# A change to a kernel

A Trainium2 kernel in raw Bass. Each change is traced through the code before it is run; then its result is given, and at the end why.

## The inputs

From the reference program:

~~~python
D_MODEL = 1024
BATCH = 1
SEQ = 1024
DEPTH = 2
N_A_LAYERS = DEPTH // 2
N_B_LAYERS = DEPTH - N_A_LAYERS
CONV_WIDTH = 31
N_HEADS = 8
HEAD_DIM = D_MODEL // N_HEADS // 2
V_DIM = 2 * HEAD_DIM
QK_WIDTH = N_HEADS * 2 * HEAD_DIM
V_WIDTH = N_HEADS * V_DIM
D_FF = -(-(8 * D_MODEL) // (3 * 256)) * 256
Q_BLOCK = 128
EPS = 1e-6
kernel_name = "yoco_conformer_diffattn_alibi"
_drawn_inputs = setup_inputs
def setup_inputs(seed: int = 0) -> dict:
    key = jax.random.key(seed)
    ks = iter(jax.random.split(key, 32))
    f32 = jnp.float32
    def nrm(shape, scale):
        return jax.random.normal(next(ks), shape, f32) * scale
    def gain(shape):
        return 1.0 + nrm(shape, 0.02)
    D = D_MODEL
    return {
        "x": nrm((BATCH, SEQ, D), 1.0),
        "conv_norm_g": gain((N_A_LAYERS, D)),
        "pw1_w": nrm((N_A_LAYERS, D, 2 * D), D ** -0.5),
        "pw1_b": nrm((N_A_LAYERS, 2 * D), 0.02),
        "dw_w": nrm((N_A_LAYERS, CONV_WIDTH, D), CONV_WIDTH ** -0.5),
        "dw_b": nrm((N_A_LAYERS, D), 0.02),
        "conv_ln_g": gain((N_A_LAYERS, D)),
        "conv_ln_b": nrm((N_A_LAYERS, D), 0.02),
        "pw2_w": nrm((N_A_LAYERS, D, D), D ** -0.5),
        "pw2_b": nrm((N_A_LAYERS, D), 0.02),
        "kv_norm_g": gain((D,)),
        "w_k": nrm((D, QK_WIDTH), D ** -0.5),
        "w_v": nrm((D, V_WIDTH), D ** -0.5),
        "attn_norm_g": gain((N_B_LAYERS, D)),
        "w_q": nrm((N_B_LAYERS, D, QK_WIDTH), D ** -0.5),
        "lambda_q1": nrm((N_B_LAYERS, HEAD_DIM), 0.1),
        "lambda_k1": nrm((N_B_LAYERS, HEAD_DIM), 0.1),
        "lambda_q2": nrm((N_B_LAYERS, HEAD_DIM), 0.1),
        "lambda_k2": nrm((N_B_LAYERS, HEAD_DIM), 0.1),
        "subln_g": gain((N_B_LAYERS, V_DIM)),
        "w_o": nrm((N_B_LAYERS, V_WIDTH, D), V_WIDTH ** -0.5),
        "ffn_norm_g": gain((DEPTH, D)),
        "ffn_w1": nrm((DEPTH, D, D_FF), D ** -0.5),
        "ffn_w3": nrm((DEPTH, D, D_FF), D ** -0.5),
        "ffn_w2": nrm((DEPTH, D_FF, D), D_FF ** -0.5),
        "final_norm_g": gain((D,)),
    }
def setup_inputs(seed=0):
    import zlib
    import numpy as np
    out = dict(_drawn_inputs(seed))
    spreads = {}
    factors = {'conv_norm_g': 3.462,
     'pw1_b': 2.898,
     'conv_ln_g': 2.968,
     'conv_ln_b': 3.198,
     'kv_norm_g': 4.477,
     'attn_norm_g': 6.401,
     'lambda_k2': 4.003,
     'subln_g': 6.205,
     'ffn_norm_g': 2.88,
     'final_norm_g': 2.812}
    for name, (base, spread) in spreads.items():
        noise = np.random.default_rng([zlib.crc32(name.encode()), seed]).standard_normal(out[name].shape)
        drawn = base * np.exp(spread * noise) if base else spread * noise
        out[name] = __import__('jax').numpy.asarray(drawn.astype(out[name].dtype))
    for name, factor in factors.items():
        out[name] = (out[name] * factor).astype(out[name].dtype)
    return out
~~~

## The kernel

This version passes the check below. Parts that the changes do not touch are left out, as marked.

~~~python
import math
from contextlib import ExitStack
from dataclasses import dataclass
import concourse.bass as bass
from concourse import mybir
F32 = mybir.dt.float32
F32R = mybir.dt.float32r
F16 = mybir.dt.float16
ALU = mybir.AluOpType
ACT = mybir.ActivationFunctionType
AX_X = mybir.AxisListType.X
P = 128
D = 1024
T = 1024
HT = 512
KC = D // P
# ... lines 17 to 19 left out
CW = 31
PAD = CW - 1
# ... lines 22 to 28 left out
RING = 4
LA, LB = 0, 1
@dataclass(frozen=True)
class Ffn:
    layer: int
    halves: tuple
    sizes: tuple
    block0: int
    result0: int
    hidden0: int
    plain0: int
    added0: int
    scaled: bool
    tail: bool = False
    @property
    def nh(self):
        return len(self.halves)
    def first(self, g):
        return sum(self.sizes[:g])
    def order(self):
        b = self.block0
        for g, size in enumerate(self.sizes):
            for c in range(size):
                for what in ("w1", "w3"):
                    yield g, what, c, b
                    b += 1
            if self.tail and g == len(self.sizes) - 1:
                return
            for n in range(KC):
                yield g, "w2", n, b
                b += 1
    def blocks(self):
        return sum(2 * s + KC for s in self.sizes) - self.tail * KC
    def results(self):
        return self.blocks() * self.nh
    def result(self, b, i):
        return (b - self.block0) * self.nh + i
    def hidden(self, g, c, i):
        return self.hidden0 + (self.first(g) + c) * self.nh + i
    def plain(self, g, c, i):
        return self.plain0 + (self.first(g) + c) * self.nh + i
    def added(self, g, n, i):
        return self.added0 + (g * KC + n) * self.nh + i
    def last_added(self, n, i):
# ... lines 73 to 79 stand in the diff
WO0 = ATT0 + 3 * HEADS
F1 = Ffn(1, (LA, LB), (4,), WO0 + KC + 1, F0B.result0 + F0B.results(), 2 * FC, FC, 6 * KC, False, True)
TAIL = F1.block0 + F1.blocks()
BLOCKS = TAIL
# ... lines 84 to 87 left out
USLOTS = 8
# ... lines 89 to 100 left out
DOWN_ADDS = (each(("sum", (0, 0))), each(("product", (0, 0))),
# ... lines 102 to 114 left out
def ring_load(d):
    p, k = divmod(d, PAIRS)
    return list(RINGED).index(p) * PAIRS + k
LOAD_STEPS = [d for d in range(STEPS_D) if d // PAIRS != D_S3]
LOAD_SEMS = 8
def loads_through(d):
    g = LOAD_STEPS.index(d)
# ... lines 122 to 128 left out
def adds_through(p, n=None):
    before = sum(len(a) for a in DOWN_ADDS[:p])
    if n is None:
        return before + len(DOWN_ADDS[p])
# ... lines 133 to 140 stand in the diff
    return (4, 0, 4, 0, 4, 0, 2, 6)[i]
Y_BLOCKS = (4, 5, 6, 7, 0, 1, 2, 3)
# ... lines 143 to 155 stand in the diff
        return F0A.result0 + F0A.results() + b - PW2B + 1
    if b < ATT0:
        return F0B.result0 + b - F0B.block0 + 1
    return F1.result0 + 2 * (b - F1.block0 + 1)
SUM_LN_A, SUM_F0A, SUM_LN_B, SUM_F0B, SUM_ATT_A, SUM_ATT_B, SUM_F1 = range(7)
ADDED_UP = (SUM_LN_A, SUM_F0A, SUM_LN_B, SUM_F0B, SUM_ATT_A, SUM_ATT_B, SUM_F1)
SUM_MATMULS = (1, 1, 1, 1, 1, 1, 2)
def square(v, k, hf=0):
# ... lines 164 to 166 left out
def squares_added(v, k, hf=0):
    return ADDED_UP.index(v) * (KC - 1) + (k if v < SUM_F1 else 2 * k - 1 + hf)
Y_TURN_AT = {(D_22, 5): 0, (D_22, 6): 1, (D_22, 9): 2, (D_22, 10): 3}
def y_behind(d):
    return Y_TURN_AT.get((d // PAIRS, d % PAIRS)) if d >= 0 else None
# ... lines 172 to 231 left out
    for k, hf in OPERAND_AT.get((h, i), ()):
# ... lines 233 to 242 left out
    bank, before, idle, holder = {}, {}, [0, 1, 6], {0: None, 1: None, 6: None}
# ... lines 244 to 261 left out
KB = 1024
X_AT = 0
S_AT = 32 * KB
G_AT = S_AT + 64 * KB
RAW_AT = G_AT + 48 * KB
W_AT = RAW_AT + 8 * KB
RSTD_AT = W_AT + 32 * KB
R_AT = RSTD_AT + 4 * KB
SMALL_AT = R_AT + 18 * KB
UP = PAD + HT
def trunk(nc, a, out):
    with ExitStack() as ctx:
# ... lines 274 to 280 left out
        Sh = at("Sh", [P, 2, KC, HT], F32R, S_AT)
        Sl = at("Sl", [P, 2, KC, HT], F32R, S_AT + 32 * KB)
# ... lines 283 to 294 left out
        sq = at("sq", [P, 2, HT], F32, G_AT + 41 * KB)
# ... lines 296 to 298 left out
        upB = at("upB", [P, KC, UP], F32, R_AT)
# ... lines 300 to 340 left out
        Wh = [at(f"Wh{r}", [P, KC, P], F32R, W_AT + r * 8 * KB) for r in range(RING)]
        Wl = [at(f"Wl{r}", [P, KC, P], F32R, W_AT + r * 8 * KB + 4 * KB) for r in range(RING)]
        rstd = at("rstd", [P, 2, HT], F32, RSTD_AT)
        vS = at("vS", [P, T], F32, R_AT)
        bias = at("bias", [P, T], F16, R_AT + 4 * KB)
# ... lines 346 to 368 left out
        ps = nc.alloc_psum_tensor("ps", [P, 8, HT], F32)
        def col(name, k=0):
            return vec[:, bass.ds(VECS[name][0] + k, 1)]
# ... lines 372 to 402 left out
        mm = sem("mm")
# ... lines 404 to 406 left out
        acc_ok = sem("acc_ok")
# ... lines 408 to 410 left out
        sig_ok = sem("sig_ok")
        u_ok = sem("u_ok")
        zero_ok = sem("zero_ok")
        pad_ok = sem("pad_ok")
        conv_s = sem("conv_s")
        diag_ok = sem("diag_ok")
        tap_mm = sem("tap_mm")
        cpe_ok = sem("cpe_ok")
# ... lines 419 to 502 left out
        SLOT = {Q_R: 0, K_R: 1, V_R: 3}
# ... lines 504 to 510 left out
        def down_size(b):
            for f in (F0A, F0B, F1):
                if f.block0 <= b < f.block0 + f.blocks():
                    for g, what, c, at_b in f.order():
                        if at_b == b and what == "w2":
# ... lines 516 to 524 stand in the diff
            else:
                engine.wait_ge(d_step, d + 1 - d // PAIRS)
        def tiles(u):
# ... lines 528 to 534 left out
        def loaded(engine, d):
            engine.wait_ge(dw_in[LOAD_STEPS.index(d) % LOAD_SEMS], 16 * loads_through(d))
        def hidden_chunk(d):
            if from_tiles(d):
                return gtile[HIDDEN_SUM[d // PAIRS]][d % PAIRS][:, :]
            return graw[HIDDEN_LOADS.index(d) % GRING][:, :]
        @block.sync
        def _(sp):
# ... lines 543 to 552 left out
            def load(b, src):
                if b >= 2:
                    sp.wait_ge(w_lo, b - 1)
                sp.dma_start(raw[b % 2][:, 0:src.shape[1], :], src).then_inc(raw_in[b % 2], 16)
            pw1 = a["pw1_w"][0].rearrange("(k p) n -> p k n", p=P)
            pw2 = a["pw2_w"][0].rearrange("(k p) n -> p k n", p=P)
            def cols(w, n):
                return w[:, :, n * P:(n + 1) * P]
# ... lines 561 to 583 left out
            def up_load_first(u):
                if u:
                    sp.wait_ge(u_sum, 4 * u)
                else:
                    sp.wait_ge(w_lo, TAIL)
# ... lines 589 to 602 left out
            def sum_store(u, n):
                sp.wait_ge(t_sum, 4 * (u // 2) + (T_3, T_1, T_2, T_4).index(n) + 1)
# ... lines 605 to 634 left out
            def hidden_load(d):
# ... lines 636 to 647 left out
                else:
                    c, hf = {D_12: (k + PAIRS, LA), D_11: (k, LA), D_S4: (k + PAIRS, LB)}[p]
                    if c in FIRST:
                        sp.wait_ge(g_st[hf], 16 * (FIRST.index(c) + 1))
                    else:
                        sp.wait_ge(g_out[tiles(u).index((c, hf))], 16 * (u // 2 + 1))
# ... lines 654 to 662 left out
            def second_layer():
# ... lines 664 to 666 left out
                for i in range(len(blocks)):
                    if i + 4 < len(blocks):
                        _, what, c, b = blocks[i + 4]
# ... lines 670 to 711 left out
            def y_store(i):
                sp.wait_ge(y_ok, i + 1)
                t = Y_BLOCKS[i]
# ... lines 715 to 720 stand in the diff
            ffn(F0B)
            wq = a["w_q"][0].rearrange("(k p) n -> p k n", p=P)
            wk = a["w_k"].rearrange("(k p) n -> p k n", p=P)
            wv = a["w_v"].rearrange("(k p) n -> p k n", p=P)
            def att_load(h, r):
                if h < HEADS:
                    load(att_block(h, r), (wq, wk, wv)[r][:, :, h * P:(h + 1) * P])
# ... lines 728 to 762 left out
        def _(pool):
# ... lines 764 to 769 left out
            pool.memset(upA[:, :, 0:PAD], 0.0).then_inc(zero_ok, 1)
            def att_passed(h, r):
# ... lines 772 to 777 left out
                pool.tensor_tensor(raw[b % 2][:, :, :], raw[b % 2][:, :, :], g, ALU.mult).then_inc(raw_ok, 1)
# ... lines 779 to 785 left out
            pool.tensor_scalar(bt, sc1[:, :], Q_SHIFT / QK_SCALE, 0.0, ALU.mult, ALU.add).then_inc(bias_ok, 1)
            def head_bias(h):
# ... lines 788 to 790 left out
                pool.tensor_scalar(bt, bt, 0.5, 0.0, ALU.mult, ALU.add).then_inc(bias_ok, 1)
# ... lines 792 to 806 left out
        def _(act):
            def squares(v, n, src, ready, value, hf=0):
                act.wait_ge(ready, value)
                j = n if v < SUM_F1 else 2 * n + hf
                buf = sq if v < SUM_F1 else sq1
                if v in ADDED_UP:
# ... lines 813 to 815 left out
                    elif n >= 3:
                        act.wait_ge(acc_ok, squares_added(v, n - 2) if v < SUM_F1 else squares_added(v, n - 1, hf))
                    elif n == 2 and v == SUM_F1:
                        act.wait_ge(acc_ok, squares_added(v, 1, hf))
# ... lines 820 to 824 left out
            def root(n, hf, v, j=0, bank=5):
                act.wait_ge(sum_mm, sums_through(v, j))
                act.activation(rstd[:, hf, :], ps[:, bank, :], ACT.Sqrt, bias=eps, scale=1.0 / D).then_inc(std_ok, 1)
# ... lines 828 to 841 stand in the diff
            act.wait_ge(consts, 4)
            act.activation(spare, eps, ACT.Sqrt)
            for t in range(TB):
                act.wait_ge(x_in[t], 16)
                act.activation(flat(sq[:, :, :]), xrow[:, t, :], ACT.Square,
                               accum_out=xss[:, t:t + 1]).then_inc(xss_ok, 1)
                act.wait_ge(xss_ok, t + 1)
                act.activation(xrs[:, t:t + 1], xss[:, t:t + 1], ACT.Sqrt, bias=eps, scale=1.0 / D).then_inc(xsd_ok, 1)
                if t == 3:
                    hi(0)
                    act.wait_ge(vec_ev, 3)
                    for k in range(KC):
                        act.wait_ge(xn_t, k + 1)
                        act.activation(Sh[:, LA, k, :], ps[:, k, :], ACT.Copy,
                                       scale=col("conv_norm_g", k)).then_inc(s_hi, 1)
                    hi(1)
            for k in range(KC):
                act.wait_ge(xn_t, KC + k + 1)
                act.activation(Sh[:, LB, k, :], ps[:, 4 + k % 4, :], ACT.Copy,
                               scale=col("conv_norm_g", k)).then_inc(s_hi, 1)
# ... lines 862 to 868 left out
                act.activation(diag[:, j % DIAGS, :], ident[:, :], ACT.Copy,
                               scale=dw[:, j * KC + CONV_PE:j * KC + CONV_PE + 1]).then_inc(diag_ok, 1)
# ... lines 871 to 877 stand in the diff
                act.wait_ge(u_ok, pair(n, LA) + 1)
                act.activation(upB[:, n, 0:PAD], upA[:, n, HT:UP], ACT.Copy).then_inc(pad_ok, 1)
            for n in range(LATE):
                for hf in (LA, LB):
                    hi(gate_block(n) + 2 + hf)
# ... lines 883 to 888 stand in the diff
                pad(n)
                if n == 3:
                    for j in range(DIAGS):
                        diagonal(j)
            hi(gate_block(CONV_PE))
            hi(gate_block(CONV_PE) + 1)
            for n in range(LATE, KC):
# ... lines 896 to 900 left out
            act.activation(cvA[:, CONV_PE, :], ps[:, 6, :], ACT.Identity, bias=col("dw_b", CONV_PE)).then_inc(cpe_ok, 1)
# ... lines 902 to 906 left out
            def ln_split(hf, n):
                c = (cvB if hf else cvA)[:, n, :]
                act.wait_ge(ln_t, KC * hf + n + 1)
                act.activation(c, c, ACT.Silu, bias=col("conv_ln_b", n), scale=col("conv_ln_g", n)).then_inc(ln_y, 1)
                act.wait_ge(ln_y, KC * hf + n + 1)
                if hf == LB and n == 0:
                    act.wait_ge(mm, F0A.result0 + UP_END)
                act.activation(Sh[:, LA, n, :], c, ACT.Copy).then_inc(s_hi, 1)
# ... lines 915 to 917 left out
            gate(LATE, LB)
            act.activation(spare, eps, ACT.Sqrt)
            root(0, LA, SUM_LN_A)
            for n in range(KC):
                ln_split(LA, n)
                if n in (3, 5):
# ... lines 924 to 936 stand in the diff
                        hi(b + 2)
                    elif i:
                        hi(b + 2)
                    beside(i)
                    for j, hf in enumerate(f.halves):
                        h = f.hidden(g, c, j)
                        act_in = tmp1[:, hf, 0, :] if f.nh == 2 else tmp[:, c % 2, :]
                        if what == "w1" and f.scaled:
                            r = f.result(b, j)
                            act.wait_ge(mm, f.result0 + r + 1)
# ... lines 947 to 949 left out
                        elif what == "w1":
                            act.wait_ge(t1_ok, f.plain(g, c, j) + 1)
                            act.activation(act_in, act_in, ACT.Silu).then_inc(silu_ok, 1)
                        elif what == "w3" and f is not F1:
# ... lines 954 to 967 left out
            for n in range(KC):
                hi(PW2B + n + 2)
                act.wait_ge(x_ok, KC + n + 1)
                act.activation(by_block(Sh[:, LB, n, :]), X(n, LB), ACT.Copy,
                               scale=col("ffn_norm_g", n)).then_inc(s_hi, 1)
                squares(SUM_F0B, n, X(n, LB), x_ok, KC + n + 1)
            root(3, LB, SUM_F0B)
            def att_high(hf, n, f):
                act.wait_ge(add_ok, f.last_added(n, 0) + 1)
                act.activation(by_block(Sh[:, hf, n, :]), X(n, hf), ACT.Copy).then_inc(s_hi, 1)
# ... lines 978 to 993 left out
            def att_split(h, r):
# ... lines 995 to 998 left out
                else:
                    act.wait_ge(mm, results_through(ATT0 - 1))
                act.activation(flat(Wh[SLOT[r]]), flat(raw[b % 2]), ACT.Copy).then_inc(w_hi, 1)
            def wo_split(n):
# ... lines 1003 to 1013 left out
                act.activation(flat(Wh[n % 4][:, 0:size, :]), flat(raw[b % 2][:, 0:size, :]), ACT.Copy).then_inc(w_hi, 1)
# ... lines 1015 to 1183 left out
            act.wait_ge(mm, results_through(TAIL - 1))
# ... lines 1185 to 1199 left out
            def y_square(t):
# ... lines 1201 to 1205 left out
                act.activation(xrs[:, t:t + 1], yss[:, t:t + 1], ACT.Sqrt, bias=eps, scale=1.0 / D).then_inc(ysd_ok, 1)
            for d in range(STEPS_D):
# ... lines 1208 to 1214 left out
                if d < USLOTS:
                    act.wait_ge(up_mm, ALL_PRODUCTS - USLOTS + d + 1)
# ... lines 1217 to 1241 left out
        def _(dve):
            def lo(b):
                if b >= BLOCKS:
                    return
                n = down_size(b)
                dve.wait_ge(w_hi, b + 1)
                dve.tensor_tensor(flat(ring_lo(b)), flat(raw[b % 2][:, 0:n, :]), flat(ring_hi(b)).bitcast(F32),
                                  ALU.subtract).then_inc(w_lo, 1)
            def add_square(v, n, hf=0):
                to, buf, j = (added_up(v)[:, :], sq, n - 1) if v < SUM_F1 else (acc1[:, hf, :], sq1, hf)
                dve.wait_ge(sq_ok, square(v, n, hf) + 1)
                if n > 1:
                    dve.wait_ge(acc_ok, squares_added(v, n - 1, hf))
                dve.tensor_tensor(to, to, buf[:, j % 2, :], ALU.add).then_inc(acc_ok, 1)
# ... lines 1256 to 1258 left out
            def x_scaled(t):
# ... lines 1260 to 1264 left out
                dve.tensor_scalar(xn[:, t % 4, :], xrow[:, t, :], xrs[:, t:t + 1], None, ALU.mult).then_inc(xn_ok, 1)
            def x_low(hf, k):
                dve.wait_ge(s_hi, KC * hf + k + 1)
                dve.scalar_tensor_tensor(Sl[:, hf, k, :], ps[:, 4 + k % 4 if hf else k, :], col("conv_norm_g", k),
                                         Sh[:, hf, k, :].bitcast(F32), ALU.mult, ALU.subtract).then_inc(s_lo, 1)
# ... lines 1270 to 1279 left out
            lo(1)
# ... lines 1281 to 1284 left out
            def glu(n, hf):
                dve.wait_ge(mm, 2 * pair(n, hf) + 2)
                dve.wait_ge(sig_ok, pair(n, hf) + 1)
                dve.scalar_tensor_tensor((upB if hf else upA)[:, n, PAD:UP], ps[:, 2 * hf + 1, :], col("pw1_b", n),
                                         tmp[:, hf, :], ALU.add, ALU.mult).then_inc(u_ok, 1)
            def conv(hf, i):
                n, i = i // CONV_OPS, i % CONV_OPS
                up, o = (upB, cvB[:, n, :]) if hf else (upA, cvA[:, n, :])
                before = (CONV_PE * hf + n) * CW
                if i == CW:
                    dve.wait_ge(conv_s, before + CW)
                    dve.tensor_tensor(o, o, cacc[:, :], ALU.add).then_inc(cv_ok, 1)
                    return
                dst = cacc[:, :] if i % 2 else o
                j = i // 2 + (TAPS0 if i % 2 else 0)
                wj = dw[:, j * KC + n:j * KC + n + 1]
                src = up[:, n, j:j + HT]
                if i == 0:
                    dve.wait_ge(u_ok, 2 * KC if hf else pair(n, LA) + 1)
                    dve.wait_ge(pad_ok if hf else zero_ok, n + 1 if hf else 1)
                    dve.tensor_scalar(dst, src, wj, col("dw_b", n), ALU.mult, ALU.add).then_inc(conv_s, 1)
                elif i == 1:
                    if hf or n:
                        dve.wait_ge(cv_ok, CONV_PE * hf + n)
                    dve.tensor_scalar(dst, src, wj, None, ALU.mult).then_inc(conv_s, 1)
                else:
                    dve.wait_ge(conv_s, before + i - 1)
                    dve.scalar_tensor_tensor(dst, src, wj, dst, ALU.mult, ALU.add).then_inc(conv_s, 1)
            lo(2)
            lo(3)
            dve.wait_ge(lam_in, 16 * 4)
            dve.tensor_tensor(lpair[:, :, :], lamv[:, 0:4:2, :], lamv[:, 1:4:2, :], ALU.mult).then_inc(lam_s, 1)
            dve.wait_ge(lam_s, 1)
            dve.tensor_reduce(lsum, lpair[:, :, :], AX_X, ALU.add).then_inc(lam_s, 1)
            dve.wait_ge(vec_ev, 3)
            dve.tensor_scalar(sub_g, col("subln_g"), 1.0 - LAMBDA_INIT, None, ALU.mult).then_inc(lam_s, 1)
            glu(0, LA)
            for n in range(CONV_PE):
                for i in range(CONV_OPS):
                    if i == 0 and n == 2:
                        dve.wait_ge(lam_e, 1)
# ... lines 1326 to 1332 stand in the diff
                        if i == lo0:
                            lo(gate_block(n) + 4)
                        if i == lo1:
                            lo(gate_block(n) + 5)
                        if i == glu0:
                            glu(n + 1, LA)
                    if i == 30 and n + 1 == LATE:
# ... lines 1340 to 1344 left out
            def ln_scale(hf, n):
                c = (cvB if hf else cvA)[:, n, :]
                dve.wait_ge(xc_ok, KC * hf + n + 1)
                dve.tensor_tensor(c, c, rstd[:, hf, :], ALU.mult).then_inc(ln_t, 1)
            def ln_low(hf, n):
                dve.wait_ge(s_hi, ((OP_LN_B if hf else OP_LN_A)) * KC + n + 1)
                dve.tensor_tensor(Sl[:, LA, n, :], (cvB if hf else cvA)[:, n, :], Sh[:, LA, n, :].bitcast(F32),
# ... lines 1352 to 1354 left out
            dve.wait_ge(cpe_ok, 1)
# ... lines 1356 to 1364 left out
            glu(LATE, LB)
            for n in range(KC):
                ln_low(LA, n)
                if n in (4, 6):
# ... lines 1369 to 1384 stand in the diff
                if n < KC:
                    if n >= 4:
                        dve.wait_ge(s_lo, OP_F0A * KC + n - 3)
                    dve.tensor_tensor(by_block(tmp[:, n % 4, :]), X(n, LA), by_block(rstd[:, LA, :]),
                                      ALU.mult).then_inc(fx_ok, 1)
                if n >= 2:
                    m = n - 2
# ... lines 1392 to 1397 stand in the diff
                    dve.wait_ge(hid_hi, h + 1)
                    dve.tensor_tensor(G0l[:, c, :], tmp[:, 2 + c % 2, :], G0h[:, c, :].bitcast(F32),
                                      ALU.subtract).then_inc(hid_lo, 1)
                left = None
                for i, (g, what, c, b) in enumerate(f.order()):
# ... lines 1403 to 1406 left out
                    if f is not F1:
                        lo(b + 2)
                    elif i:
                        lo(b + 2)
                    beside(i)
                    for j, hf in enumerate(f.halves):
# ... lines 1413 to 1417 left out
                        if what == "w1" and not f.scaled:
                            dve.wait_ge(mm, f.result0 + r + 1)
                            if f is F1 and c:
                                dve.wait_ge(g_ok, h - 1)
                            dve.tensor_tensor(plain, ps[:, bank, :], rstd[:, hf, :], ALU.mult).then_inc(t1_ok, 1)
                        elif what == "w3" and f.scaled:
                            dve.wait_ge(mm, f.result0 + r + 1)
                            dve.wait_ge(silu_ok, h + 1)
                            dve.tensor_tensor(gated, ps[:, bank, :], plain, ALU.mult).then_inc(g_ok, 1)
                            left = g, c
                        elif what == "w3":
                            t = f.plain(g, c, j)
                            dve.wait_ge(mm, f.result0 + r + 1)
                            if f is F1 and c:
                                dve.wait_ge(g_st[hf], 16 * c)
                            dve.tensor_tensor(gated, ps[:, bank, :], rstd[:, hf, :], ALU.mult).then_inc(t3_ok, 1)
                            dve.wait_ge(t3_ok, t + 1)
                            dve.wait_ge(silu_ok, h + 1)
                            dve.tensor_tensor(gated, gated, plain, ALU.mult).then_inc(g_ok, 1)
                            if f is not F1:
                                left = g, c
                        elif what == "w2":
# ... lines 1440 to 1445 stand in the diff
                    dve.wait_ge(mu_ok, 2)
                    dve.wait_ge(cv_ok, CONV_PE + KC)
# ... lines 1448 to 1462 left out
            ffn(F0A, beside_f0a)
            def operand_low(op, hf, n, gain=None):
                dve.wait_ge(s_hi, op + 1)
                dve.scalar_tensor_tensor(by_block(Sl[:, hf, n, :]), X(n, hf), 1.0 if gain is None else gain,
                                         by_block(Sh[:, hf, n, :].bitcast(F32)), ALU.mult, ALU.subtract).then_inc(s_lo, 1)
# ... lines 1468 to 1495 left out
            def wo_lo(n):
# ... lines 1497 to 1500 left out
                dve.tensor_tensor(flat(Wl[n % 4][:, 0:size, :]), flat(raw[b % 2][:, 0:size, :]),
                                  flat(Wh[n % 4][:, 0:size, :]).bitcast(F32), ALU.subtract).then_inc(w_lo, 1)
            def projected(h, m):
# ... lines 1504 to 1507 left out
                if m < 2:
                    dve.scalar_tensor_tensor(qS[:, cs], ps[:, BANK["p", h, m], :], Q_SHIFT, rstd[:, m % 2, :],
                                             ALU.mult, ALU.mult).then_inc(pj_ev, 1)
                else:
                    dve.tensor_tensor((kS, vS)[m // 2 - 1][:, cs], ps[:, BANK["p", h, m], :], rstd[:, m % 2, :],
                                      ALU.mult).then_inc(pj_ev, 1)
            def qk_low(h, hf):
                cs = slice(hf * HT, (hf + 1) * HT)
                for n, (lo, hi, st) in enumerate(((Ql, Qh, qS), (Kl, Kh, kS))):
                    dve.wait_ge(qk_hi, 4 * h + 2 * hf + n + 1)
                    dve.tensor_tensor(lo[:, cs], st[:, cs], hi[:, cs].bitcast(F32), ALU.subtract).then_inc(qk_lo, 1)
            def score_rows(t, c):
# ... lines 1520 to 1526 left out
                dve.tensor_tensor_reduce(sc1[:, 0:w] if c else sc0[:, t % 2, 0:w],
                                         flat(ps[:, 2 + 2 * c:4 + 2 * c, :])[:, 0:w], bias[:, b0:b0 + w],
                                         -QK_SCALE / Q_SHIFT, 3e38, ALU.add, ALU.min, negmax[:, m:m + 1]).then_inc(s_ev, 1)
            def att_weights(t):
# ... lines 1531 to 1537 left out
                dve.tensor_scalar(rlam, rowsum[:, m:m + 1], rr[:, 1:2], neg_lam, ALU.mult, ALU.mult).then_inc(att_s, 1)
                dve.wait_ge(att_s, 2 * t + 2)
                dve.scalar_tensor_tensor(p0, sc1[:, 0:w], rlam, p0, ALU.mult, ALU.add).then_inc(a_ok, 1)
# ... lines 1541 to 1554 left out
            def out_norm(h, i0, i1, turn):
# ... lines 1556 to 1559 left out
                dve.tensor_tensor(oss(h, i0, i1), oss(h, i0, i1), first_shares(h, i0, i1),
                                  ALU.mult).then_inc(orec_ok, 1)
                dve.wait_ge(orec_ok, 2 * turn + 2)
                dve.tensor_tensor(o, o, oss(h, i0, i1).unsqueeze(2).to_broadcast([P, i1 - i0, P]),
                                  ALU.mult).then_inc(o_ev, 1)
            def operand_low_part(k, hf):
                dve.wait_ge(o_hi, OPERAND_TURN[k, hf] + 1)
                dve.scalar_tensor_tensor(Sl[:, hf, k, :], ps[:, BANK["b", k, hf], :], sub_g,
                                         Sh[:, hf, k, :].bitcast(F32), ALU.mult, ALU.subtract).then_inc(o_lo, 1)
# ... lines 1569 to 1770 left out
            def down_sums(d):
# ... lines 1772 to 1781 left out
                else:
                    dve.wait_ge(dw_sum, weight_sums(D_S2 * PAIRS + k))
                    dve.tensor_tensor(w, w, two, ALU.add if p == D_S1 else ALU.subtract).then_inc(dw_sum, 1)
# ... lines 1785 to 1832 left out
            def down_adds(p, i0, i1):
                done = adds_through(p - 1) if p else 0
                for i in range(i0, min(i1, len(DOWN_ADDS[p]))):
                    n, what, to = DOWN_ADDS[p][i]
# ... lines 1837 to 1843 left out
                    if to == "sum":
                        dve.tensor_tensor(usum[:, n, :], src, usum[:, n, :], ALU.add).then_inc(dx_ok, 1)
                    else:
                        x = X(HC * to[0] + n, to[1])
                        dve.tensor_tensor(x, by_block(src), x, ALU.add).then_inc(dx_ok, 1)
            def y_row(t):
# ... lines 1850 to 1853 left out
                dve.scalar_tensor_tensor(yout[t][:, :], flat(ps[:, b0:b0 + 2, :]), xrs[:, t:t + 1],
                                         grow[:, :], ALU.mult, ALU.mult).then_inc(y_ok, 1)
# ... lines 1856 to 1875 left out
        def _(pe):
# ... lines 1877 to 1890 left out
            def product(dst, lh, ll, rh, rl, start, stop):
                pe.matmul(dst, ll, rh, start=start, stop=False)
# ... lines 1893 to 1899 stand in the diff
                    if ready is not None:
                        ready(k)
                    ins = product(ps[:, bank, :], Wh[s][:, k, :], Wl[s][:, k, :], src_h[:, k, :], src_l[:, k, :],
                                  k == 0, k == chunks - 1)
                ins.then_inc(mm, 1)
# ... lines 1905 to 1908 left out
            def pw1_pair(n, hf):
                for _ in pw1_results(n, hf):
                    pass
            def pw1_results(n, hf):
                ready = s_ready(hf * KC) if n == 0 else None
                for what in range(2):
# ... lines 1915 to 1921 stand in the diff
            def x_raw(q0):
                for q in range(q0, q0 + 4):
# ... lines 1924 to 1931 left out
            def mean(hf, n):
                if hf == LA and n == CONV_PE:
                    pe.wait_ge(cpe_ok, 1)
# ... lines 1935 to 1940 left out
            def sum_up(v, hf=0, bank=5):
                pe.wait_ge(acc_ok, squares_added(v, KC - 1, hf))
                if v:
                    pe.wait_ge(std_ok, v)
                else:
                    pe.wait_ge(xr_ev, 2 * KC)
                pe.matmul(ps[:, bank, :], ones[:, :], added_up(v)[:, :] if v < SUM_F1 else acc1[:, hf, :], start=True,
                          stop=True).then_inc(sum_mm, 1)
            pw1_pair(0, LA)
# ... lines 1950 to 1956 left out
                    ins = transpose(ps[:, 4 + k % 4, t * P:(t + 1) * P], xn[:, t, k * P:(k + 1) * P])
                ins.then_inc(xn_t, 1)
# ... lines 1959 to 1965 stand in the diff
                    mean(LA, n - 3)
            for n in range(LATE, KC):
                pw1_pair(n, LA)
                for m in (2 * n - 9, 2 * n - 8):
                    if m < LATE:
                        mean(LA, m)
            pe.wait_ge(u_ok, pair(CONV_PE, LA) + 1)
# ... lines 1973 to 1978 left out
            for n in range(LATE, KC):
                mean(LA, n)
            pw1_pair(LATE, LB)
            sum_up(SUM_LN_A)
            pw1_pair(CONV_PE, LB)
# ... lines 1984 to 1990 stand in the diff
                    return first(r)
                r -= ring
                for g, what, c, b in f.order():
                    j = r - (b - f.block0) * f.nh
                    if 0 <= j < f.nh:
                        if what == "w1":
                            return (silu_ok, f.hidden(g, c, j) + 1) if f.scaled else (t1_ok, f.plain(g, c, j) + 1)
                        if what == "w3":
# ... lines 1999 to 2005 stand in the diff
                    pe.wait_ge(*freed(f, f.result(b, j), first))
                chunks = KC
                for k in range(chunks):
                    for m in range(3):
                        for j in f.halves:
                            if m == 0 and i == 0:
                                pe.wait_ge(s_lo, op * KC + f.nh * k + j + 1)
                            h, l = Sh[:, j, k, :], Sl[:, j, k, :]
                            ins = pe.matmul(ps[:, banks[j], :], (Wh if m else Wl)[s][:, k, :], l if m == 1 else h,
                                            start=k == 0 and m == 0, stop=k == chunks - 1 and m == 2)
                            if k == chunks - 1 and m == 2:
                                ins.then_inc(mm, 1)
            def ffn(f, op, first, beside):
                for i, (g, what, c, b) in enumerate(f.order()):
                    if f.nh == 2 and b < TAIL - 1:
                        both(f, op, first, i, g, what, c, b)
                        beside(i)
                        continue
                    for j, hf in enumerate(f.halves):
                        r = f.result(b, j)
                        bank = r % 6 if f.nh == 2 else r % 4
                        free, value = freed(f, r, first)
# ... lines 2028 to 2043 left out
            for n in range(KC):
                free, value = (add_ok, 3 * KC - 4 + n + 1) if n < 4 else (x_ok, KC + n - 3)
# ... lines 2046 to 2066 left out
            def project(h, m, k0, k1, turn=None):
                slot, hf = SLOT[m // 2], m % 2
# ... lines 2069 to 2110 left out
            def values(h, pair):
# ... lines 2112 to 2114 left out
                if pair % 2 == 0:
                    pe.wait_ge(tr_ev, SPLIT_TURN["v", h, pair // 2] + 1)
                    if h or pair:
                        pe.wait_ge(ot_ev, 2 * h + pair // 2)
# ... lines 2119 to 2319 left out
~~~

## The check

Each version is built for the chip and then run in the instruction-level simulator with its race detector on. The run must end, and the outputs must be finite and agree with the reference within bounds. A version can fail by a data race, a semaphore race, a deadlock, NaN or inf, wrong values, a read of memory that it has not written, or a refusal by the build. The simulator fills memory that was never written with NaN and refuses most reads of bytes that still belong to an earlier tile. The race detector takes semaphore waits and drains, with what follows from them, as order. Queue order serves between TensorE's matmuls and transposes, except in the row-tile case below; on another engine it does not order a compute instruction's write after an earlier compute instruction's read, whatever the distance. It also counts as data races, when nothing orders them, two engines on one PSUM bank and 32-partition quadrant, reads included; two matmuls from different row tiles of one tiling mode into one bank and quadrant; and two Pool instructions in which different Q7 cores both read or both write the same 16 partitions, the cores being counted from each operand's start partition. A wait on an engine's compute instruction covers its earlier compute instructions. Most reads of SBUF or PSUM bytes last written under another tensor's name are refused, padding included.

## Change 1, to the kernel above

~~~diff
--- before.py
+++ after.py
@@ -73,7 +73,8 @@
         return self.added(len(self.sizes) - 1, n, i)
 PW1 = 0
 PW2A = PW1 + 2 * KC
-F0A = Ffn(0, (LA,), (8, 7, 7), PW2A + KC, 5 * KC, 0, 0, 0, True)
+AGAIN = PW2A + KC
+F0A = Ffn(0, (LA,), (8, 7, 7), AGAIN + 2, 5 * KC, 0, 0, 0, True)
 PW2B = F0A.block0 + F0A.blocks()
 F0B = Ffn(0, (LB,), (8, 7, 7), PW2B + KC, F0A.result0 + F0A.results() + KC, FC, 0, 3 * KC, False)
 ATT0 = F0B.block0 + F0B.blocks()
@@ -133,8 +134,12 @@
     return before + max(i for i, (m, what, _) in enumerate(DOWN_ADDS[p]) if m == n and what == "product") + 1
 def ubank(q):
     return UBANKS[q % len(UBANKS)]
+def slot(b):
+    return (b if b < AGAIN else b + 2) % RING
+def slot_before(b):
+    return b - {AGAIN: 2, AGAIN + 1: 2, AGAIN + 2: 6, AGAIN + 3: 6}.get(b, RING)
 def uslot(q):
-    return (q + 2 * (TAIL % RING)) % USLOTS
+    return (q + 2 * slot(TAIL)) % USLOTS
 def down_slot(d):
     return uslot(ALL_PRODUCTS + d)
 def turn_bank(i):
@@ -143,13 +148,18 @@
 LATE = KC - 2
 CONV_PE = KC - 1
 DIAGS = 22
+BEHIND = LATE - 1
 def pair(n, hf):
-    return 2 * n + hf if n < LATE else 2 * LATE + 2 * hf + n - LATE
+    return PAIRS1.index((n, hf))
+PAIRS1 = [(n, hf) for n in range(BEHIND) for hf in (LA, LB)] + [(n, LA) for n in range(BEHIND, KC)] + \
+    [(n, LB) for n in range(LATE, KC)] + [(BEHIND, LB)]
+def pair_before(n, hf):
+    return pair(n - 2 if (n, hf) == (LATE, LB) else n - 1, hf)
 def results_through(b):
     if b < PW2A:
-        return 2 * pair(b // 2, LB) + b % 2 + 1
+        return 2 * pair(b // 2, LA if b // 2 == BEHIND else LB) + b % 2 + 1
     if b < F0A.block0:
-        return 4 * KC + b - PW2A + 1
+        return 4 * KC - 2 + b - PW2A + 1
     if b < PW2B:
         return F0A.result0 + b - F0A.block0 + 1
     if b < F0B.block0:
@@ -516,9 +526,9 @@
                             return f.sizes[g]
             return HEADS - 1 if WO0 <= b < WO0 + KC else KC
         def ring_hi(b):
-            return Wh[b % RING][:, 0:down_size(b), :]
+            return Wh[slot(b)][:, 0:down_size(b), :]
         def ring_lo(b):
-            return Wl[b % RING][:, 0:down_size(b), :]
+            return Wl[slot(b)][:, 0:down_size(b), :]
         def step_done(engine, d):
             if d % PAIRS == PAIRS - 1:
                 engine.wait_ge(d_res, HC * (d // PAIRS + 1))
@@ -715,6 +725,8 @@
                 sp.dma_start(out[0, t * P:(t + 1) * P, :], yout[i][:, :]).then_inc(stored, 16)
             for n in range(KC):
                 load(PW2A + n, cols(pw2, n))
+            load(AGAIN, cols(pw1, KC + BEHIND))
+            load(AGAIN + 1, cols(pw1, BEHIND))
             ffn(F0A)
             for n in range(KC):
                 load(PW2B + n, cols(pw2, n))
@@ -828,14 +840,14 @@
             def hi(b):
                 if b >= BLOCKS:
                     return
-                s = b % RING
+                s = slot(b)
                 n = down_size(b)
                 if ATT0 <= b < WO0:
                     act.wait_ge(raw_ok, b - ATT0 + 1)
                 else:
                     act.wait_ge(raw_in[b % 2], 16 * (b // 2 + 1))
                 if b >= F1.block0 + RING or RING <= b < F1.block0:
-                    act.wait_ge(mm, results_through(b - RING))
+                    act.wait_ge(mm, results_through(slot_before(b)))
                 elif b >= F1.block0:
                     act.wait_ge(wo_mm, result_at(KC - 4 + s, LB) + 1 if s else 4 * KC)
                 act.activation(flat(ring_hi(b)), flat(raw[b % 2][:, 0:n, :]), ACT.Copy).then_inc(w_hi, 1)
@@ -871,7 +883,7 @@
             def gate(n, hf):
                 act.wait_ge(mm, 2 * pair(n, hf) + 1)
                 if n:
-                    act.wait_ge(u_ok, pair(n - 1, hf) + 1)
+                    act.wait_ge(u_ok, pair_before(n, hf) + 1)
                 act.activation(tmp[:, hf, :], ps[:, 2 * hf, :], ACT.Sigmoid,
                                bias=col("pw1_b", KC + n)).then_inc(sig_ok, 1)
             def pad(n):
@@ -883,6 +895,8 @@
                     if n == 1 and hf == LA:
                         act.wait_ge(lam_s, 2)
                         act.activation(lexp, lsum, ACT.Exp).then_inc(lam_e, 1)
+                    if (n, hf) == (BEHIND, LB):
+                        continue
                     gate(n, hf)
                     if n in (1, 2):
                         x_copies(8 * (n - 1) + 4 * hf)
@@ -924,13 +938,21 @@
                     hi(PW2A + n // 2 - 1)
             gate(CONV_PE, LB)
             for n in range(KC):
-                hi(PW2A + n + 2)
+                if n < KC - 1:
+                    hi(PW2A + n + 2)
                 squares(SUM_F0A, n, X(n, LA), x_ok, n + 1)
+            hi(AGAIN + 1)
             act.activation(spare, eps, ACT.Sqrt)
+            hi(F0A.block0)
             root(1, LA, SUM_F0A)
             for n in range(KC):
                 act.wait_ge(fx_ok, n + 1)
                 act.activation(Sh[:, LA, n, :], tmp[:, n % 4, :], ACT.Copy, scale=col("ffn_norm_g", n)).then_inc(s_hi, 1)
+                if n == 3:
+                    hi(F0A.block0 + 1)
+            act.wait_ge(mm, F0A.result0 - 1)
+            act.wait_ge(acc_ok, squares_added(SUM_F0A, KC - 1))
+            act.activation(sq[:, 0, :], ps[:, 6, :], ACT.Sigmoid, bias=col("pw1_b", KC + BEHIND)).then_inc(sig_ok, 1)
             def ffn(f, beside):
                 for i, (g, what, c, b) in enumerate(f.order()):
                     if f is not F1:
@@ -1326,7 +1348,7 @@
                         dve.tensor_tensor(neg_lam, lexp[:, 1:2], lexp[:, 0:1], ALU.subtract).then_inc(lam_s, 1)
                         dve.wait_ge(lam_s, 4)
                         dve.tensor_scalar(neg_lam, neg_lam, -LAMBDA_INIT, None, ALU.add).then_inc(lam_s, 1)
-                    if i == 8 and n < LATE:
+                    if i == 8 and n < BEHIND:
                         glu(n, LB)
                     if n + 2 < KC:
                         lo0, lo1, glu0 = (16, 24, 28) if n + 1 < LATE else (9, 16, 14)
@@ -1369,16 +1391,21 @@
                     lo(PW2A + n // 2 - 2)
             glu(CONV_PE, LB)
             def pw2_out(hf, n):
-                r = (F0A.result0 if hf == LA else F0B.result0) - KC + n
+                r = (F0A.result0 - 2 if hf == LA else F0B.result0) - KC + n
                 dve.wait_ge(mm, r + 1)
                 dve.scalar_tensor_tensor(X(n, hf), by_block(ps[:, n % 4, :]), col("pw2_b", n), X(n, hf),
                                          ALU.add, ALU.add).then_inc(x_ok, 1)
             for n in range(KC):
-                lo(PW2A + n + 2)
+                if n < KC - 2:
+                    lo(PW2A + n + 2)
                 pw2_out(LA, n)
                 if n >= 2:
                     add_square(SUM_F0A, n - 1)
+                if n == KC - 2:
+                    lo(AGAIN)
             add_square(SUM_F0A, KC - 1)
+            lo(AGAIN + 1)
+            lo(F0A.block0)
             recip(1, LA)
             dve.wait_ge(rstd_ok, 2)
             for n in range(KC + 2):
@@ -1392,6 +1419,13 @@
                     dve.wait_ge(s_hi, OP_F0A * KC + m + 1)
                     dve.scalar_tensor_tensor(Sl[:, LA, m, :], tmp[:, m % 4, :], col("ffn_norm_g", m),
                                              Sh[:, LA, m, :].bitcast(F32), ALU.mult, ALU.subtract).then_inc(s_lo, 1)
+                if n == 5:
+                    lo(F0A.block0 + 1)
+            def glu_behind():
+                dve.wait_ge(mm, F0A.result0)
+                dve.wait_ge(sig_ok, pair(BEHIND, LB) + 1)
+                dve.scalar_tensor_tensor(upB[:, BEHIND, PAD:UP], ps[:, 7, :], col("pw1_b", BEHIND), sq[:, 0, :],
+                                         ALU.add, ALU.mult).then_inc(u_ok, 1)
             def ffn(f, beside):
                 def low(g, c, j, hf):
                     h = f.hidden(g, c, j)
@@ -1440,6 +1474,8 @@
                             dve.wait_ge(mm, f.result0 + r + 1)
                             dve.tensor_tensor(X(c, hf), by_block(ps[:, bank, :]), X(c, hf), ALU.add).then_inc(add_ok, 1)
             def beside_f0a(i):
+                if i == 0:
+                    glu_behind()
                 for s in range(STEPS * i, min(STEPS * (i + 1), KC * CONV_OPS)):
                     conv(LB, s)
                 if i == CENTRE_AT:
@@ -1893,7 +1929,7 @@
                 pe.matmul(dst, lh, rl, start=False, stop=False)
                 return pe.matmul(dst, lh, rh, start=False, stop=stop)
             def dense(b, bank, src_h, src_l, chunks, free, value, ready=None):
-                s = b % RING
+                s = slot(b)
                 pe.wait_ge(w_lo, b + 1)
                 pe.wait_ge(free, value)
                 for k in range(chunks):
@@ -1915,7 +1951,7 @@
                     if n == 0:
                         free, value = s_lo, KC * hf + 1 + what
                     else:
-                        free, value = (u_ok if what else sig_ok), pair(n - 1, hf) + 1
+                        free, value = (u_ok if what else sig_ok), pair_before(n, hf) + 1
                     dense(gate_block(n) + what, 2 * hf + what, Sh[:, hf], Sl[:, hf], KC, free, value, ready)
                     ready = None
                     yield what
@@ -1959,7 +1995,8 @@
             pw1_pair(0, LB)
             for n in range(1, LATE):
                 for hf in (LA, LB):
-                    pw1_pair(n, hf)
+                    if (n, hf) != (BEHIND, LB):
+                        pw1_pair(n, hf)
                     if n < 3:
                         x_raw(8 * (n - 1) + 4 * hf)
                 if n >= 3:
@@ -1984,7 +2021,11 @@
             for n in range(KC):
                 free, value = (u_ok, pair(CONV_PE, n // 2) + 1) if n < 4 else (x_ok, n - 3)
                 dense(PW2A + n, n % 4, Sh[:, LA], Sl[:, LA], KC, free, value, s_ready(OP_LN_A * KC) if n == 0 else None)
-            sum_up(SUM_F0A)
+            def sum_beside(k):
+                if k == 4:
+                    sum_up(SUM_F0A)
+            for what in range(2):
+                dense(AGAIN + what, 6 + what, Sh[:, LB], Sl[:, LB], KC, cpe_ok, 1, None if what else sum_beside)
             def freed(f, r, first):
                 ring = 6 if f.nh == 2 else 4
                 if r < ring:
@@ -1999,7 +2040,7 @@
                             return (g_ok, f.hidden(g, c, j) + 1) if f.scaled else (t3_ok, f.plain(g, c, j) + 1)
                         return add_ok, f.added(g, c, j) + 1
             def both(f, op, first, i, g, what, c, b):
-                s = b % RING
+                s = slot(b)
                 banks = [f.result(b, j) % 6 for j in f.halves]
                 pe.wait_ge(w_lo, b + 1)
                 for j in f.halves:
~~~

### Trace

**Step 1. The hunks in order.**
- Block table: AGAIN = 24, two new weight blocks 24 and 25, F0A.block0 = 26. Later blocks move up by 2.
- `slot` and `slot_before`: the mapping of blocks to Wh/Wl slots; `uslot` now uses `slot(TAIL)`.
- BEHIND = 5, `PAIRS1`, `pair`, `pair_before`, `results_through`: indices into mm, sig_ok and u_ok.
- `ring_hi`, `ring_lo`: use `slot`.
- SP: two more loads into `raw`.
- ACT `hi`, `gate`: new waits. The gate of (5, LB) is skipped.
- ACT after pw2: order of hi(24) to hi(27), then a Sigmoid from bank 6 into `sq[:, 0]`.
- DVE: glu(5, LB) leaves the first convolution. lo(24) to lo(27) are replaced, and `glu_behind` reads bank 7 and `sq[:, 0]` and writes `upB[:, 5]`.
- PE: pair (5, LB) is skipped, two denses are added into banks 6 and 7, and `sum_up(SUM_F0A)` moves inside the first. `both` and `dense` use `slot`.

**Step 2. Ring slots.** Block 23 has slot 3, 24 has slot 2, 25 has 3, 26 has 0, 27 has 1, 28 has 2. Who used each one last? Slot 2: block 22, and `slot_before(24)` = 22. Slot 3: 23, and slot_before(25) = 23. Slot 0: 20 = 26-6. Slot 1: 21 = 27-6. Block 28 looks at 24, slot 2. All agree. At the far end F0A has 68 blocks, so PW2B = 94, F0B starts at 102, ATT0 = 170, WO0 = 194 and F1 starts at 203. slot(203) = 205 % 4 = 1, and formerly 201 % 4 = 1, so the wo_mm expression over `s` keeps its meaning. slot(TAIL) equals the former TAIL % RING. Parity of b is kept by a shift of 2, so raw[b % 2] and 16 * (b // 2 + 1) stay matched.

**Step 3. Pair order on three engines.** PAIRS1 gives (0,A)..(4,B) as 0..9, (5,A)=10, (6,A)=11, (7,A)=12, (6,B)=13, (7,B)=14, (5,B)=15. PE runs n = 1..5 without (5,B), then (6,A), (7,A), (6,B), (7,B): the same order. On DVE, glu(n, LB) at i == 8 holds only for n < 5; n=4 gives (4,B) then (5,A), n=5 gives (6,A), and glu(LATE, LB), glu(CONV_PE, LB) follow. The place of glu(7,LA) is left out, near `if i == 30 and n + 1 == LATE`. ACT skips only the gate: `continue` stands after the hi call, so hi(13) is still issued, and pad(5) is outside the inner loop.

**Step 4. Banks 2 and 3 at the gap.** Could (6,B) overwrite a bank not yet read? pair_before(6, LB) = pair(4, LB) = 9, so PE waits for sig_ok or u_ok at 10. The last user of banks 2 and 3 was (4,B). The gate's tmp[:, 1] has the same predecessor and waits for u_ok 10. For (6,A) the predecessor is (5,A), value 11. These are the right readers.

**Step 5. mm values.** Fifteen pairs give 30, eight pw2 results 38, the two new denses 40 = F0A.result0. results_through(10) = 21 and (11) = 22, the LA use of blocks 10 and 11. results_through(12) = 27, (15) = 30, (16) = 31, (23) = 38, (24) = 39, (25) = 40, (26) = 41. pw2_out(LA, n) has r = 40-2-8+n and waits for 31+n, correct. The pw2 denses wait for u_ok 13 on banks 0 and 1 and 15 on banks 2 and 3, after (7,A) and (7,B).

**Step 6. Does the new interleaving deadlock?**
- ACT: hi(18)..hi(24) at n=0..6, each before squares(n); squares(7); hi(25); hi(26); root; fx copies 0..3; hi(27).
- DVE: lo(18)..lo(23) at n=0..5; pw2_out(6), add_square(5), lo(24); pw2_out(7), add_square(6), add_square(7), lo(25), lo(26), recip; lo(27) at n == 5.

Load 24 waits for w_lo 23 (lo(22), n=4). hi(24) waits for mm 37, block 22, which needs w_lo 23. Load 25 waits for w_lo 24 and hi(25) for mm 38. Load 26 needs lo(24); hi(26) needs mm 35. PE in dense(24) stops at k == 4 for the last acc_ok; DVE's add_square(7) needs squares(7) on ACT, which precedes hi(25). Nothing there needs the end of dense(24), since pw2_out(7) needs only mm 38. root then gets sum_mm. hi(27) needs mm 36 and load 27, which needs lo(25). DVE's lo(27) follows m = 3, needing s_hi of copy 3, which precedes hi(27). No cycle appears. ffn starts with hi(28), waiting for mm 39, after the Sigmoid that waits for 39 also.

**Step 7. The open group in bank 6.** sum_up starts a group in bank 5 while bank 6's is open. The Trainium skill's PSUM page says that a first_mm clears bits only in its own 2 KiB bank, so bank 6 keeps its sum.

**Step 8. Banks 6 and 7 before and after.** The denses wait for cpe_ok 1, which covers ACT's read of bank 6. Is bank 7 free? Earlier DVE readers precede lo(24), which PE waits for through w_lo 25. The mean's bank is in left-out lines, but its consumers lead to ln_t and s_hi, before pw2. F0A uses r % 4, banks 0 to 3. Any LB mean needs cv_ok from conv(LB), behind glu_behind, and that has waited for sig_ok 16.

**Step 9. Is the half-B operand still there?** Sh[:, LB] and Sl[:, LB] are now read later. ln_split writes `Sh[:, LA, n, :]` for both halves and F0A's operand is LA also. cvB's address is left out and might lie in that area. Its first write is conv(LB, 0), issued after `dve.wait_ge(mm, F0A.result0)` in glu_behind, so all reads by blocks 24 and 25 are complete.

**Step 10. sq as the gate's buffer.** ACT waits for acc_ok of squares_added(SUM_F0A, 7), so DVE has read every earlier square. DVE reads it after sig_ok 16. The next ACT write, for SUM_LN_B, needs centred LB values, which follow conv and so glu_behind on DVE. The name is `sq` on both sides.

**Step 11. Values and legality.** Block 24 is columns KC+5, with bias KC+BEHIND in the Sigmoid; block 25 is columns 5, with bias BEHIND in glu_behind. These match the pw1 pairing of gate and value. The DVE instruction has one PSUM tensor and one SBUF tensor. The upB write goes to [PAD:UP], 512 columns, and conv(LB, i=0) waits for u_ok 2*KC = 16, which exactly counts it.

**Step 12. Names.** `project` has a local `slot`, inside its own function, so dense still sees the module's. Whether left-out lines retain a `% RING` on a shifted block cannot be told; F0A's uses printed here are converted.

**Step 13. Weighing.** No printed line yields a fault. The riskiest access is the late read of Sh/Sl[:, LB] beside a possible cvB overlay, closed by `dve.wait_ge(mm, F0A.result0)` before conv(LB). Next is slot reuse for 26 and 27, closed by `slot_before`. The forecast is that the version should pass, with left-out allocations and indices as the remaining doubt.

Verdict before the run: it passes the check (chance of passing: 83 in 100).

### Result

The version passed the check. It also gave the right result on a Trainium2 chip.

## Why change 1 passed

A near version failed with a data race:

~~~text
RaceCondition: Single-core race (core 0)
WRITE(cvB_53) without proper synchronization with prior op READ(Sl_52) which is PE instruction #1110, but this WRITE is only synchronized with PE instructions through #1108.
Prior Instruction I-11449 :  PE Matmult out=[dt.float32@ps_set+3584:[[4096, 128], [1, 512]]] in=[dt.float32r@Sl_52_set+4096:[[8192, 128], [1, 512]], dt.float32r@Wh1_197_set:[[1024, 128], [1, 128]]] start_tensor_calc=False stop_tensor_calc=False tile_size=(128, 128) tile_position=(0, 0) 
[cut]
~~~

From that version to this one (the hunks that bear on the fault; 8 others are left out):

~~~diff
--- before.py
+++ after.py
@@ -1317,5 +1323,5 @@
                 src = up[:, n, j:j + HT]
                 if i == 0:
-                    dve.wait_ge(u_ok, pair(BEHIND if n >= BEHIND else KC - 1, LB) + 1 if hf else pair(n, LA) + 1)
+                    dve.wait_ge(u_ok, 2 * KC if hf else pair(n, LA) + 1)
                     dve.wait_ge(pad_ok if hf else zero_ok, n + 1 if hf else 1)
                     dve.tensor_scalar(dst, src, wj, col("dw_b", n), ALU.mult, ALU.add).then_inc(conv_s, 1)
@@ -1465,5 +1475,5 @@
                             dve.tensor_tensor(X(c, hf), by_block(ps[:, bank, :]), X(c, hf), ALU.add).then_inc(add_ok, 1)
             def beside_f0a(i):
-                if i == 1:
+                if i == 0:
                     glu_behind()
                 for s in range(STEPS * i, min(STEPS * (i + 1), KC * CONV_OPS)):
~~~

The place most easily broken is the late reading of `Sh[:, LB]` and `Sl[:, LB]` by blocks 24 and 25, beside the first writes of `cvB`. In `beside_f0a`, `if i == 0: glu_behind()` stands before the loop of `conv(LB, s)`. `glu_behind` begins with `dve.wait_ge(mm, F0A.result0)`, which is 40: sixteen pairs less the postponed one give 30, pw2 gives 38, the two new products give 40. The last matmul of block 25 has therefore finished before any `cvB` write. `conv` also waits for `u_ok` 2 * KC = 16, which only `glu_behind`'s increment completes.

The near version called `glu_behind` at `i == 1`, and for n < 5 `conv` waited for `pair(KC - 1, LB) + 1` = 15, met by the glu of (7, LB). Its message names exactly this pair: a `cvB` write against a matmul that reads `Sl` at element 4096 (half LB, k = 0) into `ps` + 3584, which is bank 7, so block 25. The write was ordered only through PE #1108, the read was #1110. The message also shows that `cvB` shares bytes with `Sl`; the address line of `cvB` is left out. The deciding rule, that a write must be ordered after an earlier read on another engine, comes from the check's race detector and the message.

The trace in hindsight. The forecast was right. Step 9 decided it: it raised the possible overlay of `cvB` on the half-B operand and closed it with the wait in `glu_behind`; Step 11 adds the `u_ok` 16 wait. Steps 3 (place of glu(7, LA)), 8 (the mean's bank), 9 (address of `cvB`), 10 (what precedes the squares of SUM_LN_B) and 12 rested partly on left-out lines. The near message settles that `cvB` overlaps `Sl`; the pass shows no race or wrong value in this simulated run from the left-out indices or the mean's bank. The chip run gave the right result too.

To carry over. When a matrix product is postponed in a kernel with overlaid buffers, find the first write to any tensor that may share its operand's bytes and check that a wait that covers the last postponed matmul, directly or through another engine's waits, stands before it on the writing engine.
